# A change to a kernel

A Trainium2 kernel in Tile. Each change is traced through the code before it is run; then its result is given, and at the end why.

## The inputs

From the reference program:

~~~python
D_MODEL = 1024
BATCH = 1
SEQ = 256
DEPTH = 1
N_HEADS_ATT = 8
HEAD_DIM_ATT = 64
ATT_WIDTH = N_HEADS_ATT * HEAD_DIM_ATT
MOBA_BLOCK = 256
MOBA_TOPK = 3
MOBA_QCHUNK = 16
N_HEADS_RW = 8
HEAD_DIM_RW = 64
RW_WIDTH = N_HEADS_RW * HEAD_DIM_RW
DECAY_LORA = 64
ICLR_LORA = 64
VMIX_LORA = 32
RW_SHIFT_WIDTH = 3 * RW_WIDTH + DECAY_LORA + ICLR_LORA
IN_WIDTHS = (ATT_WIDTH, ATT_WIDTH, ATT_WIDTH, ATT_WIDTH, RW_SHIFT_WIDTH, RW_WIDTH, D_MODEL, D_MODEL)
D_IN = 4 * ATT_WIDTH + RW_SHIFT_WIDTH + RW_WIDTH + 2 * D_MODEL
RMS_EPS = 1e-6
GN_EPS = 64e-5
L2_EPS = 1e-12
NEG_INF = -1e30
kernel_name = "hybrid_moba_rwkv7_gated_block"
_drawn_inputs = setup_inputs
def setup_inputs(seed: int = 0) -> dict:
    key = jax.random.key(seed)
    ks = jax.random.split(key, 24)
    f32 = jnp.float32
    L, D, Lv = DEPTH, D_MODEL, DEPTH - 1
    def nrm(k, shape, scale):
        return jax.random.normal(k, shape, f32) * scale
    return {
        "x": nrm(ks[0], (BATCH, SEQ, D), 1.0),
        "norm_pre": 1.0 + nrm(ks[1], (L, D), 0.05),
        "norm_post": 1.0 + nrm(ks[2], (L, D), 0.05),
        "w_in": nrm(ks[3], (L, D, D_IN), D ** -0.5),
        "rw_mu": jax.random.uniform(ks[4], (L, RW_SHIFT_WIDTH), f32, 0.0, 1.0),
        "rw_w0": jax.random.uniform(ks[5], (L, RW_WIDTH), f32, -6.0, 0.5),
        "rw_w_up": nrm(ks[6], (L, DECAY_LORA, RW_WIDTH), 0.1 * DECAY_LORA ** -0.5),
        "rw_a0": nrm(ks[7], (L, RW_WIDTH), 0.5),
        "rw_a_up": nrm(ks[8], (L, ICLR_LORA, RW_WIDTH), 0.5 * ICLR_LORA ** -0.5),
        "rw_k_k": 0.85 + nrm(ks[9], (L, RW_WIDTH), 0.05),
        "rw_k_a": 1.0 + nrm(ks[10], (L, RW_WIDTH), 0.05),
        "rw_r_k": nrm(ks[11], (L, RW_WIDTH), 0.1),
        "rw_ln_g": 1.0 + nrm(ks[12], (L, RW_WIDTH), 0.05),
        "rw_ln_b": nrm(ks[13], (L, RW_WIDTH), 0.02),
        "rw_vmix_down": nrm(ks[14], (Lv, D, VMIX_LORA), D ** -0.5),
        "rw_vmix_mu": jax.random.uniform(ks[15], (Lv, VMIX_LORA), f32, 0.0, 1.0),
        "rw_vmix_up": nrm(ks[16], (Lv, VMIX_LORA, RW_WIDTH), 0.5 * VMIX_LORA ** -0.5),
        "rw_vmix0": nrm(ks[17], (Lv, RW_WIDTH), 0.5),
        "w_up_att": nrm(ks[18], (L, ATT_WIDTH, D), ATT_WIDTH ** -0.5),
        "w_up_rw": nrm(ks[19], (L, RW_WIDTH, D), RW_WIDTH ** -0.5),
        "w_out": nrm(ks[20], (L, D, D), D ** -0.5),
    }
def setup_inputs(seed=0):
    import zlib
    import numpy as np
    out = dict(_drawn_inputs(seed))
    spreads = {}
    factors = {'rw_w_up': 8.0, 'rw_ln_b': 4.428}
    for name, (base, spread) in spreads.items():
        noise = np.random.default_rng([zlib.crc32(name.encode()), seed]).standard_normal(out[name].shape)
        drawn = base * np.exp(spread * noise) if base else spread * noise
        out[name] = __import__('jax').numpy.asarray(drawn.astype(out[name].dtype))
    for name, factor in factors.items():
        out[name] = (out[name] * factor).astype(out[name].dtype)
    return out
~~~

## The kernel

This version passes the check below.

~~~python
from contextlib import ExitStack
import concourse.bass as bass
import concourse.tile as tile
from concourse import mybir
from concourse.masks import make_identity
from concourse._compat import with_exitstack
F32 = mybir.dt.float32
F32R = mybir.dt.float32r
I32 = mybir.dt.int32
AF = mybir.ActivationFunctionType
ALU = mybir.AluOpType
PSUM = bass.MemoryType.PSUM
DRAM = bass.MemoryType.DRAM
P = 128
T = 256
D = 1024
KD = D // P
NP = 4
C = 64
NCH = T // C
DECAY_SCALE = 0.6065306597126334
RMS_EPS = 1e-6
GN_EPS = 64e-5
BIG = 1e33
DMA_SLOTS, SUB_STEPS = 3, 2
LOOKAHEAD = 3
PV_NPRE, PV_MU, PV_W0, PV_A0, PV_KK, PV_KA, PV_RK, PV_LNG, PV_LNB = 0, 8, 21, 25, 29, 33, 37, 41, 45
PV_N = 49
@with_exitstack
def block_kernel(ctx: ExitStack, tc: tile.TileContext, x, wp, pv, lora, npost, out, dbg=None):
    nc = tc.nc
    const = ctx.enter_context(tc.tile_pool(name="const", bufs=1))
    wraw_p = ctx.enter_context(tc.tile_pool(name="wraw", bufs=4))
    whi_p = ctx.enter_context(tc.tile_pool(name="whi", bufs=3))
    wlo_p = ctx.enter_context(tc.tile_pool(name="wlo", bufs=3))
    tmp = ctx.enter_context(tc.tile_pool(name="tmp", bufs=2))
    ps_mm = ctx.enter_context(tc.tile_pool(name="ps_mm", bufs=3, space=PSUM))
    ps_sm = ctx.enter_context(tc.tile_pool(name="ps_sm", bufs=5, space=PSUM))
    dram = ctx.enter_context(tc.tile_pool(name="dscratch", bufs=1, space=DRAM))
    def mmps():
        return ps_mm.tile([P, 512], F32, name="mmps")
    def smps():
        return ps_sm.tile([P, 512], F32, name="smps")
    def ct(shape, name, dt=F32):
        return const.tile(shape, dt, name=name)
    def tt(shape, name, dt=F32, bufs=None):
        return tmp.tile(shape, dt, name=name, **({} if bufs is None else {"bufs": bufs}))
    def tg():
        return tmp.tile([P, T], F32, name="gen", bufs=10)
    def p4(ps):
        return ps[:, 0:NP * C].rearrange("p (q n) -> p q n", q=NP)
    nc.scalar.preload_act_table_set("sqrt_and_others")
    xt = [tt([P, D], "slot") for _ in range(2)]
    for i in range(2):
        nc.sync.dma_start(out=xt[i], in_=x[i * P:(i + 1) * P, :])
    pvt = ct([P, PV_N], "pvt")
    nc.scalar.dma_start(out=pvt, in_=pv)
    lor = ct([P, 512], "lor")
    def pvc(off, j):
        return pvt[:, off + j:off + j + 1]
    ident = ct([P, P], "ident")
    make_identity(nc, ident)
    eps_rms = ct([P, 1], "eps_rms")
    nc.gpsimd.memset(eps_rms, RMS_EPS)
    eps_gn = ct([P, 1], "eps_gn")
    nc.gpsimd.memset(eps_gn, GN_EPS)
    onesb = ct([P, P], "onesb")
    nc.gpsimd.memset(onesb, 0.0)
    nc.gpsimd.memset(onesb[0:64, 0:64], 1.0)
    nc.gpsimd.memset(onesb[64:128, 64:128], 1.0)
    cent = ct([P, 64], "cent")
    for h in range(2):
        nc.gpsimd.tensor_scalar(out=cent[64 * h:64 * h + 64, :], in0=ident[64 * h:64 * h + 64, 64 * h:64 * h + 64],
                                scalar1=1.0, scalar2=-1.0 / 64, op0=ALU.mult, op1=ALU.add)
    msk = ct([P, P], "msk")
    nc.gpsimd.memset(msk, 1.0)
    for h in range(2):
        nc.gpsimd.affine_select(out=msk[64 * h:64 * h + 64, 0:64], in_=msk[64 * h:64 * h + 64, 0:64], pattern=[[1, 64]],
                                compare_op=ALU.is_gt, fill=0.0, base=0, channel_multiplier=-1)
        nc.gpsimd.affine_select(out=msk[64 * h:64 * h + 64, 64:128], in_=msk[64 * h:64 * h + 64, 64:128], pattern=[[1, 64]],
                                compare_op=ALU.is_ge, fill=0.0, base=0, channel_multiplier=-1)
    rst = ct([P, T], "rst")
    nc.gpsimd.memset(rst, 1.0)
    nc.gpsimd.memset(rst.rearrange("p (c t) -> p c t", c=NCH)[:, :, 0:1], 0.0)
    dist = ct([P, T], "dist")
    nc.gpsimd.iota(dist, pattern=[[-1, T]], base=P, channel_multiplier=1, allow_small_or_imprecise_dtypes=True)
    nc.gpsimd.affine_select(out=dist, in_=dist, pattern=[[-1, T]], compare_op=ALU.is_ge, fill=BIG, base=P, channel_multiplier=1)
    qsc = ct([P, NP], "qsc")
    for h in range(8):
        nc.gpsimd.memset(qsc[64 * (h % 2):64 * (h % 2) + 64, h // 2:h // 2 + 1], -0.125 * 2.0 ** (h + 1))
    omu = ct([P, 13], "omu")
    nc.vector.tensor_scalar(out=omu, in0=pvt[:, PV_MU:PV_MU + 13], scalar1=-1.0, scalar2=1.0, op0=ALU.mult, op1=ALU.add)
    oka = ct([P, 4], "oka")
    nc.vector.tensor_scalar(out=oka, in0=pvt[:, PV_KA:PV_KA + 4], scalar1=-1.0, scalar2=1.0, op0=ALU.mult, op1=ALU.add)
    ready = []
    issued = [0]
    last_split = []
    def split_tiles(b):
        if b >= wp.shape[0] - 4:
            return last_split.pop(0)
        return whi_p.tile([P, 1024], F32R, name="whi"), wlo_p.tile([P, 1024], F32R, name="wlo")
    def wblock():
        while len(ready) < LOOKAHEAD and issued[0] < wp.shape[0]:
            raw = wraw_p.tile([P, 1024], F32, name="wraw")
            nc.sync.dma_start(out=raw, in_=wp[issued[0]])
            issued[0] += 1
            hi, lo = split_tiles(issued[0] - 1)
            n = 4 if issued[0] == 1 else 1
            for q in range(n):
                qs = slice(q * 1024 // n, (q + 1) * 1024 // n)
                nc.scalar.copy(out=hi[:, qs], in_=raw[:, qs])
                nc.vector.tensor_tensor(out=lo[:, qs], in0=raw[:, qs], in1=hi[:, qs], op=ALU.subtract)
            ready.append((hi, lo))
        return ready.pop(0)
    def mm3(o, lh, ll, rh, rl, first, last):
        nc.tensor.matmul(out=o, lhsT=lh, rhs=rh, start=first, stop=False)
        nc.tensor.matmul(out=o, lhsT=lh, rhs=rl, start=False, stop=False)
        nc.tensor.matmul(out=o, lhsT=ll, rhs=rh, start=False, stop=last)
    hh = ct([P, KD, T], "hh", F32R)
    hl = ct([P, KD, T], "hl", F32R)
    ss = ct([P, 4], "ss")
    rs = ct([P, 2], "rs")
    sq = [tt([P, NCH, P], "ar").rearrange("p a b -> p (a b)") for _ in range(2)]
    for i in range(2):
        nc.scalar.activation(out=sq[0], in_=xt[i][:, 0:512], func=AF.Square, accum_out=ss[:, 2 * i:2 * i + 1])
        nc.vector.scalar_tensor_tensor(out=sq[1], in0=xt[i][:, 512:D], scalar=1.0, in1=xt[i][:, 512:D], op0=ALU.mult, op1=ALU.mult,
                                       accum_out=ss[:, 2 * i + 1:2 * i + 2])
        nc.vector.tensor_tensor(out=rs[:, i:i + 1], in0=ss[:, 2 * i:2 * i + 1], in1=ss[:, 2 * i + 1:2 * i + 2], op=ALU.add)
        nc.scalar.activation(out=rs[:, i:i + 1], in_=rs[:, i:i + 1], func=AF.Sqrt, scale=1.0 / D, bias=eps_rms)
        nc.vector.reciprocal(out=rs[:, i:i + 1], in_=rs[:, i:i + 1])
    for j in range(0, KD, 2):
        cs_ = slice(j * P, (j + 2) * P)
        nc.scalar.activation(out=xt[0][:, cs_], in_=xt[0][:, cs_], func=AF.Copy if False else AF.Identity, scale=rs[:, 0:1])
        nc.vector.tensor_scalar(out=xt[1][:, cs_], in0=xt[1][:, cs_], scalar1=rs[:, 1:2], scalar2=None, op0=ALU.mult)
        for jj in (j, j + 1):
            ps = smps()
            for i in range(2):
                nc.tensor.transpose(out=ps[:, i * P:(i + 1) * P], in_=xt[i][:, jj * P:(jj + 1) * P], identity=ident)
            nc.scalar.activation(out=hh[:, jj, :], in_=ps[:, 0:T], func=AF.Identity, scale=pvc(PV_NPRE, jj))
            nc.vector.scalar_tensor_tensor(out=hl[:, jj, :], in0=ps[:, 0:T], scalar=pvc(PV_NPRE, jj), in1=hh[:, jj, :],
                                           op0=ALU.mult, op1=ALU.subtract)
    nc.scalar.dma_start(out=lor, in_=lora)
    def proj_tile():
        hi, lo = wblock()
        ps = mmps()
        for k in range(KD):
            mm3(ps[:, 0:T], hi[:, k * P:(k + 1) * P], lo[:, k * P:(k + 1) * P], hh[:, k, :], hl[:, k, :], k == 0, k == KD - 1)
        return ps[:, 0:T]
    def shift(ps, m, dst):
        nc.scalar.activation(out=dst, in_=ps, func=AF.Identity, scale=omu[:, m:m + 1])
        nc.vector.scalar_tensor_tensor(out=dst[:, 1:T], in0=ps[:, 0:T - 1], scalar=pvc(PV_MU, m), in1=dst[:, 1:T],
                                       op0=ALU.mult, op1=ALU.add)
    ARE = ct([P, NP, NCH, P], "ARE")
    ARO = ct([P, NP, NCH, P], "ARO")
    SCE = ct([P, NP, NCH, P], "SCE")
    SCO = ct([P, NP, NCH, P], "SCO")
    BK = ct([P, NP, NCH, 3 * C], "BK")
    BKt = ct([P, 3, 2, NP, C], "BKt")
    SVE = ct([P, NCH, NP, C], "SVE")
    SVO = ct([P, NCH, NP, C], "SVO")
    UVE = ct([P, NCH, NP, C], "UVE")
    UVO = ct([P, NCH, NP, C], "UVO")
    X64 = ct([P, NP, NCH, C], "X64")
    Gc = ct([P, NP, NCH, 1], "Gc")
    bonv = ct([P, NP, T], "bonv")
    gz = ct([P, NP, T], "gz")
    nc.gpsimd.memset(SVE[0:64, 0], 0.0)
    nc.gpsimd.memset(SVO[64:128, 0], 0.0)
    nc.gpsimd.memset(X64[32:64, :, :, 0:32], 0.0)
    nc.gpsimd.memset(X64[96:128, :, :, 0:32], 0.0)
    wda = ct([P, T], "wda")
    sgs, aas = [], []
    def c4(ap):
        return ap.rearrange("p (c t) -> p c t", c=NCH)
    def lora_phase():
        ps = proj_tile()
        shift(ps, 12, wda)
        nc.scalar.activation(out=wda[0:64, :], in_=wda[0:64, :], func=AF.Tanh)
        for p in range(NP):
            pl = smps()
            nc.tensor.matmul(out=pl[:, 0:T], lhsT=lor[0:64, p * P:(p + 1) * P], rhs=wda[0:64, :], start=True, stop=True)
            sg = tt([P, T], "sg", bufs=4)
            nc.scalar.activation(out=sg, in_=pl[:, 0:T], func=AF.Sigmoid, bias=pvc(PV_W0, p))
            pa = smps()
            nc.tensor.matmul(out=pa[:, 0:T], lhsT=lor[64:128, p * P:(p + 1) * P], rhs=wda[64:128, :], start=True, stop=True)
            aa = tt([P, T], "aa", bufs=4)
            nc.scalar.activation(out=aa, in_=pa[:, 0:T], func=AF.Sigmoid, bias=pvc(PV_A0, p))
            sgs.append(sg)
            aas.append(aa)
    ks, rs_, vs = [None] * NP, [None] * NP, [None] * NP
    def k_phase(p):
        ps = proj_tile()
        k = tt([P, T], "k")
        shift(ps, 4 + p, k)
        ks[p] = k
    def r_phase(p):
        ps = proj_tile()
        r = tt([P, T], "r")
        shift(ps, p, r)
        rs_[p] = r
    def v_phase(p):
        ps = proj_tile()
        v = tt([P, T], "v")
        shift(ps, 8 + p, v)
        vs[p] = v
    def pair_phase(p):
        cs = tg()
        nc.vector.tensor_tensor_scan(out=cs, data0=rst, data1=sgs[p], initial=0.0, op0=ALU.mult, op1=ALU.add)
        Gl = tt([P, NCH, C + 1], "Gl")
        nc.gpsimd.memset(Gl[:, :, 0:1], 1.0)
        nc.scalar.activation(out=Gl[:, :, 1:C + 1], in_=c4(cs), func=AF.Exp, scale=-DECAY_SCALE)
        nc.gpsimd.tensor_copy(out=Gc[:, p], in_=Gl[:, :, C:C + 1])
        gi = tg()
        nc.scalar.activation(out=gi, in_=cs, func=AF.Exp, scale=DECAY_SCALE)
        yield
        k2 = tg()
        nc.scalar.activation(out=k2, in_=ks[p], func=AF.Square, scale=pvc(PV_KK, p))
        pn = smps()
        nc.tensor.matmul(out=pn[:, 0:T], lhsT=onesb, rhs=k2, start=True, stop=True)
        rn = tg()
        nc.vector.tensor_scalar(out=rn, in0=pn[:, 0:T], scalar1=1e-24, scalar2=None, op0=ALU.max)
        nc.vector.reciprocal(out=rn, in_=rn)
        kap = tg()
        nc.scalar.activation(out=kap, in_=ks[p], func=AF.Identity, scale=pvc(PV_KK, p))
        km = tg()
        nc.scalar.activation(out=km, in_=aas[p], func=AF.Identity, scale=pvc(PV_KA, p), bias=oka[:, p:p + 1])
        nc.vector.tensor_tensor(out=km, in0=km, in1=ks[p], op=ALU.mult)
        yield
        ar = tt([P, NCH, P], "ar")
        nc.vector.scalar_tensor_tensor(out=ar[:, :, 0:C], in0=c4(kap), scalar=-1.0, in1=Gl[:, :, 0:C], op0=ALU.mult, op1=ALU.mult)
        nc.vector.tensor_tensor(out=ar[:, :, C:2 * C], in0=c4(rs_[p]), in1=Gl[:, :, 1:C + 1], op=ALU.mult)
        nc.sync.dma_start(out=ARE[0:64, p], in_=ar[0:64])
        nc.sync.dma_start(out=ARO[64:128, p], in_=ar[64:128])
        yield
        nc.vector.tensor_tensor(out=BK[:, p, :, C:2 * C], in0=c4(km), in1=c4(gi), op=ALU.mult)
        nc.vector.tensor_tensor(out=kap, in0=kap, in1=aas[p], op=ALU.mult)
        nc.vector.tensor_tensor(out=gi, in0=gi, in1=rn, op=ALU.mult)
        nc.vector.tensor_tensor(out=BK[:, p, :, 0:C], in0=c4(kap), in1=c4(gi), op=ALU.mult)
        nc.sync.dma_start(out=BK[64:128, p, :, 2 * C:3 * C], in_=BK[64:128, p, :, 0:C])
        yield
        rk = tg()
        nc.vector.scalar_tensor_tensor(out=rk, in0=rs_[p], scalar=pvc(PV_RK, p), in1=km, op0=ALU.mult, op1=ALU.mult)
        pb = smps()
        nc.tensor.matmul(out=pb[:, 0:T], lhsT=onesb, rhs=rk, start=True, stop=True)
        nc.vector.tensor_tensor(out=bonv[:, p, :], in0=pb[:, 0:T], in1=vs[p], op=ALU.mult)
        yield
        pvv = smps().rearrange("p (c n) -> p c n", c=8)
        for c in range(NCH):
            nc.tensor.matmul(out=pvv[64:128, c, :], lhsT=vs[p][0:64, c * C:(c + 1) * C], rhs=cent[0:64, :], start=True, stop=True)
            nc.tensor.matmul(out=pvv[0:64, c, :], lhsT=vs[p][64:128, c * C:(c + 1) * C], rhs=cent[64:128, :], start=True, stop=True)
        for sl, a, b in ((slice(64, 128), SVE, UVE), (slice(0, 64), SVO, UVO)):
            nc.scalar.copy(out=a[sl, :, p, :], in_=pvv[sl, 0:NCH, :])
            nc.sync.dma_start(out=b[sl, :, p, :], in_=a[sl, :, p, :])
        yield
        for h, kd, sct in ((0, ARE, SCE), (1, ARO, SCO)):
            bs = slice(64 * h, 64 * h + 64)
            kr = slice(64 - 64 * h, 128 - 64 * h)
            sc = smps().rearrange("p (c n) -> p c n", c=NCH)
            for c in range(NCH):
                nc.tensor.matmul(out=sc[:, c, :], lhsT=BK[bs, p, c, C * h:C * h + P], rhs=ar[bs, c, :], start=True, stop=True)
            nc.vector.tensor_tensor(out=sct[:, p], in0=sc, in1=msk.unsqueeze(1).broadcast_to([P, NCH, P]), op=ALU.mult)
            nc.sync.dma_start(out=kd[kr, p], in_=sct[kr, p])
            yield
    def bkt_phase(c):
        for h in range(2):
            sl = slice(64 * h, 64 * h + 64)
            ps = p4(smps())
            for p in range(NP):
                nc.tensor.transpose(out=ps[:, p, :], in_=BK[sl, p, c, C * h:C * h + P], identity=ident[sl, sl])
            nc.scalar.copy(out=BKt[:, c, h], in_=ps)
    def inverse_phase():
        dn = dram.tile([64, 32, 32], F32, name="dn")
        dx = dram.tile([64, 32, 32], F32, name="dx")
        dt_ = dram.tile([64, 32, 32], F32, name="dt")
        for q in range(4):
            o = 32 * (q % 2)
            nc.sync.dma_start(out=dn[16 * q:16 * q + 16].rearrange("b s t -> s b t"),
                              in_=[SCE, SCO][q // 2][32 * q:32 * q + 32, :, :, o:o + 32].rearrange("s p c t -> s (p c) t"))
        fl = tt([P, 32, 32], "slot")[0:64]
        nc.sync.dma_start(out=fl, in_=dn)
        tb = tt([P, 32, 32], "slot")[0:64]
        nc.gpsimd.memset(tb, 0.0)
        nc.gpsimd.memset(tb.rearrange("b s t -> b (s t)")[:, 0:1024:33], 1.0)
        for c in range(DMA_SLOTS):
            if c < NCH - 1:
                bkt_phase(c)
            yield
        for s in range(31):
            n = 31 - s
            pr = tg()[0:64, 0:n * (s + 1)].rearrange("b (t j) -> b t j", j=s + 1)
            nc.vector.tensor_tensor(out=pr, in0=fl[:, s, s + 1:32].unsqueeze(2).broadcast_to([64, n, s + 1]),
                                    in1=tb[:, s, 0:s + 1].unsqueeze(1).broadcast_to([64, n, s + 1]), op=ALU.mult)
            nc.vector.tensor_tensor(out=tb[:, s + 1:32, 0:s + 1], in0=tb[:, s + 1:32, 0:s + 1], in1=pr, op=ALU.add)
            if s % SUB_STEPS == SUB_STEPS - 1:
                yield
        xb = tt([P, 32, 32], "slot")[0:64]
        nc.scalar.copy(out=xb, in_=tb.rearrange("b t j -> b j t"))
        nc.scalar.dma_start(out=dx, in_=xb)
        nc.scalar.dma_start(out=dt_, in_=tb)
        for q in range(4):
            o = 32 * (q % 2)
            nc.scalar.dma_start(out=X64[32 * q:32 * q + 32, :, :, o:o + 32].rearrange("s p c t -> s (p c) t"),
                                in_=dx[16 * q:16 * q + 16].rearrange("b s t -> s b t"))
            if q % 2 == 0:
                nc.scalar.dma_start(out=X64[32 * q:32 * q + 32, :, :, 32:64].rearrange("s p c t -> s (p c) t"),
                                    in_=dt_[16 * q:16 * q + 16].rearrange("b s t -> s b t"))
        for _ in range(DMA_SLOTS):
            yield
        yps = smps().rearrange("p (q c n) -> p q c n", q=NP, c=NCH)
        for p in range(NP):
            for c in range(NCH):
                for r0 in (0, 64):
                    nc.tensor.matmul(out=yps[r0 + 32:r0 + 64, p, c, :], lhsT=[SCE, SCO][r0 // 64][r0:r0 + 32, p, c, 32:64], rhs=X64[r0:r0 + 32, p, c, 32:64],
                                     start=True, stop=True)
        ysb = tt([P, NP, NCH, 32], "ysb", bufs=1)
        nc.scalar.copy(out=ysb[32:64], in_=yps[32:64])
        nc.vector.tensor_copy(out=ysb[96:128], in_=yps[96:128])
        yield
        xps = smps().rearrange("p (q c n) -> p q c n", q=NP, c=NCH)
        for p in range(NP):
            for c in range(NCH):
                for r0 in (0, 64):
                    nc.tensor.matmul(out=xps[r0:r0 + 32, p, c, :], lhsT=ysb[r0 + 32:r0 + 64, p, c, :],
                                     rhs=X64[r0 + 32:r0 + 64, p, c, 32:64], start=True, stop=True)
        nc.scalar.copy(out=X64[0:32, :, :, 32:64], in_=xps[0:32])
        nc.vector.tensor_copy(out=X64[64:96, :, :, 32:64], in_=xps[64:96])
        yield
    EV = (slice(0, 64), ARE, SVE, UVE, SCE)
    OD = (slice(64, 128), ARO, SVO, UVO, SCO)
    def chunk_phase(c):
        w = p4(smps())
        for p in range(NP):
            for fs, AR, SV, UV, SC in (EV, OD):
                nc.tensor.matmul(out=w[fs, p, :], lhsT=AR[:, p, c, 0:C], rhs=SV[:, c, p, :], start=True, stop=True)
        wsb = p4(tg())
        nc.scalar.copy(out=wsb, in_=w)
        yield
        u = p4(smps())
        for p in range(NP):
            for fs, AR, SV, UV, SC in (EV, OD):
                nc.tensor.matmul(out=u[fs, p, :], lhsT=X64[fs, p, c, :], rhs=wsb[fs, p, :], start=True, stop=True)
        nc.scalar.copy(out=UVE[0:64, c], in_=u[0:64])
        nc.vector.tensor_copy(out=UVO[64:128, c], in_=u[64:128])
        yield
        if c < NCH - 1:
            s = p4(smps())
            for p in range(NP):
                for h, (fs, AR, SV, UV, SC) in enumerate((EV, OD)):
                    nc.tensor.matmul(out=s[fs, p, :], lhsT=BKt[:, c, h, p, :], rhs=UV[:, c, p, :], start=True, stop=True)
            for fs, AR, SV, UV, SC in (EV, OD):
                gc = Gc[fs, :, c, :].broadcast_to([64, NP, C])
                dst = SV[fs, c + 1]
                nc.vector.tensor_tensor(out=dst, in0=s[fs], in1=SV[fs, c], op=ALU.add)
                nc.vector.tensor_tensor(out=dst, in0=dst, in1=gc, op=ALU.mult)
        o = p4(smps())
        for p in range(NP):
            for fs, AR, SV, UV, SC in (EV, OD):
                nc.tensor.matmul(out=o[fs, p, :], lhsT=SV[:, c, p, :], rhs=AR[:, p, c, C:2 * C], start=True, stop=False)
                nc.tensor.matmul(out=o[fs, p, :], lhsT=UV[fs, c, p, :], rhs=SC[fs, p, c, C:2 * C], start=False, stop=True)
        osb, o2 = p4(tg()), p4(tg())
        nc.scalar.activation(out=o2, in_=o, func=AF.Square)
        nc.scalar.copy(out=osb, in_=o)
        tails.append((c, osb, o2))
        yield
    tails = []
    def norm_chunk(c, osb, o2):
        ts = slice(c * C, (c + 1) * C)
        vps = p4(smps())
        nc.tensor.matmul(out=vps, lhsT=onesb, rhs=o2, start=True, stop=True)
        rv = o2
        nc.scalar.activation(out=rv, in_=vps, func=AF.Sqrt, scale=1.0 / 64, bias=eps_gn)
        nc.vector.reciprocal(out=rv, in_=rv)
        nc.vector.tensor_tensor(out=osb, in0=osb, in1=rv, op=ALU.mult)
        nc.vector.tensor_tensor(out=osb, in0=osb, in1=gz[:, :, ts], op=ALU.mult)
        nc.vector.tensor_tensor(out=osb, in0=osb, in1=bonv[:, :, ts], op=ALU.add)
        split(osb, yb[0][:, :, ts], yb[1][:, :, ts])
    def norm_phase():
        while tails:
            norm_chunk(*tails.pop(0))
            yield
    qT = ct([P, NP, T], "qT")
    kT = ct([P, NP, T], "kT")
    vtk = ct([P, 2, 512], "vtk")
    yah = ct([P, NP, T], "yah", F32R)
    yal = ct([P, NP, T], "yal", F32R)
    def av_phase():
        pa = [mmps(), mmps()]
        for b in range(4):
            hi, lo = wblock()
            for i in range(2):
                for kk in range(2):
                    k = 2 * b + kk
                    ts = slice(i * P, (i + 1) * P)
                    wsl = slice(kk * 512, (kk + 1) * 512)
                    mm = [(hh, hi), (hl, hi), (hh, lo)]
                    for n, (a, w) in enumerate(mm):
                        nc.tensor.matmul(out=pa[i], lhsT=a[:, k, ts], rhs=w[:, wsl], start=(k == 0 and n == 0), stop=(k == KD - 1 and n == 2))
            if b < 3:
                yield
        for i in range(2):
            nc.scalar.copy(out=vtk[:, i, :], in_=pa[i])
        yield
    att_o = {}
    lgs, pts = {}, {}
    def att_scores(h):
        p, sl = h // 2, slice(64 * (h % 2), 64 * (h % 2) + 64)
        s = smps()
        nc.tensor.matmul(out=s[:, 0:P], lhsT=qT[sl, p, 0:P], rhs=kT[sl, p, 0:P], start=True, stop=True)
        nc.tensor.matmul(out=s[:, P:P + T], lhsT=qT[sl, p, P:T], rhs=kT[sl, p, :], start=True, stop=True)
        lg = tt([P, 384], "lg")
        mn = tt([P, 2], "mn", bufs=3)
        nc.vector.tensor_tensor_reduce(out=lg[:, 0:P], in0=s[:, 0:P], in1=dist[:, P:T], scale=1.0, scalar=3e38,
                                       op0=ALU.add, op1=ALU.min, accum_out=mn[:, 0:1])
        nc.vector.tensor_tensor_reduce(out=lg[:, P:P + T], in0=s[:, P:P + T], in1=dist, scale=1.0, scalar=3e38,
                                       op0=ALU.add, op1=ALU.min, accum_out=mn[:, 1:2])
        sl_ = 2.0 ** -(h + 1)
        nc.gpsimd.tensor_scalar(out=mn, in0=mn, scalar1=sl_, scalar2=None, op0=ALU.mult)
        l = tt([P, 2], "l", bufs=3)
        nc.scalar.activation(out=lg[:, 0:P], in_=lg[:, 0:P], func=AF.Exp, scale=-sl_, bias=mn[:, 0:1], accum_out=l[:, 0:1])
        nc.scalar.activation(out=lg[:, P:P + T], in_=lg[:, P:P + T], func=AF.Exp, scale=-sl_, bias=mn[:, 1:2], accum_out=l[:, 1:2])
        nc.vector.reciprocal(out=l, in_=l)
        nc.vector.tensor_scalar(out=lg[:, 0:P], in0=lg[:, 0:P], scalar1=l[:, 0:1], scalar2=None, op0=ALU.mult)
        nc.vector.tensor_scalar(out=lg[:, P:P + T], in0=lg[:, P:P + T], scalar1=l[:, 1:2], scalar2=None, op0=ALU.mult)
        lgs[h] = lg
    def att_transpose(h):
        tp = smps()
        for b in range(3):
            nc.tensor.transpose(out=tp[:, b * P:(b + 1) * P], in_=lgs[h][:, b * P:(b + 1) * P], identity=ident)
        pts[h] = tt([P, 384], "pt")
        nc.scalar.copy(out=pts[h], in_=tp[:, 0:384])
    def att_values(h):
        p, sl = h // 2, slice(64 * (h % 2), 64 * (h % 2) + 64)
        pt = pts[h]
        if h % 2 == 0:
            att_o[p] = smps()
        o = att_o[p]
        nc.tensor.matmul(out=o[sl, 0:T], lhsT=vtk[:, 0, h * 64:(h + 1) * 64], rhs=pt[:, 0:T], start=True, stop=False)
        nc.tensor.matmul(out=o[sl, P:T], lhsT=vtk[:, 1, h * 64:(h + 1) * 64], rhs=pt[:, T:384], start=False, stop=True)
        if h % 2 == 1:
            att_o[p] = tt([P, T], "sg", bufs=4)
            nc.scalar.copy(out=att_o[p], in_=o[:, 0:T])
    def att_phase():
        for h in range(10):
            if h < 8:
                att_scores(h)
            if 1 <= h < 9:
                att_transpose(h - 1)
            if h >= 2:
                att_values(h - 2)
            yield
    def silu(ps, sg):
        nc.scalar.activation(out=sg, in_=ps, func=AF.Sigmoid)
        nc.vector.tensor_tensor(out=sg, in0=ps, in1=sg, op=ALU.mult)
        return sg
    def split(src, hi, lo):
        nc.scalar.copy(out=hi, in_=src)
        nc.vector.tensor_tensor(out=lo, in0=src, in1=hi, op=ALU.subtract)
    uac = []
    yb, us = [], []
    def gate(dst):
        nc.scalar.activation(out=dst, in_=proj_tile(), func=AF.Sigmoid)
    def up_pair(j0, yh, yl, done):
        hi, lo = wblock()
        for j in range(2):
            ps = mmps()[:, 0:T]
            for k in range(NP):
                ws = slice((j * NP + k) * P, (j * NP + k + 1) * P)
                mm3(ps, hi[:, ws], lo[:, ws], yh[:, k, :], yl[:, k, :], k == 0, k == NP - 1)
            done(j0 + j, ps)
    def ua(j):
        return uac[j // NP][:, j % NP, :]
    grw = []
    def up_att_done(j, ps):
        nc.vector.tensor_tensor(out=ua(j), in0=ps, in1=ua(j), op=ALU.mult)
    def up_rw_done(j, ps):
        g = grw[0][:, j, :]
        nc.vector.tensor_tensor(out=g, in0=ps, in1=g, op=ALU.mult)
        nc.vector.tensor_tensor(out=g, in0=g, in1=ua(j), op=ALU.add)
        split(g, us[0][:, j, :], us[1][:, j, :])
    class Lane:
        def __init__(self):
            self.gens = []
        def step(self):
            n = 0
            while self.gens:
                g, rate = self.gens[0]
                if n >= rate:
                    return
                try:
                    next(g)
                    n += 1
                except StopIteration:
                    self.gens.pop(0)
        def drain(self):
            while self.gens:
                self.step()
    rw, att = Lane(), Lane()
    def main():
        lora_phase()
        yield
        for p in range(NP):
            k_phase(p)
            yield
            r_phase(p)
            yield
            v_phase(p)
            rw.gens.append((pair_phase(p), 2))
            yield
        rw.gens += [(inverse_phase(), 1)] + [(chunk_phase(c), 1) for c in range(NCH)] + [(norm_phase(), 1)]
        yield from av_phase()
        for p in range(NP):
            ps = proj_tile()
            nc.scalar.activation(out=qT[:, p, :], in_=ps, func=AF.Identity, scale=qsc[:, p:p + 1])
            yield
            ps = proj_tile()
            nc.scalar.copy(out=kT[:, p, :], in_=ps)
            if p == 0:
                att.gens.append((att_phase(), 1))
            yield
        for p in range(NP):
            at = att_o[p]
            nc.vector.tensor_tensor(out=at, in0=at, in1=silu(proj_tile(), tg()), op=ALU.mult)
            split(at, yah[:, p, :], yal[:, p, :])
            yield
        for p in range(NP):
            z = silu(proj_tile(), tg())
            nc.scalar.activation(out=gz[:, p, :], in_=z, func=AF.Identity, scale=pvc(PV_LNG, p))
            nc.vector.scalar_tensor_tensor(out=bonv[:, p, :], in0=bonv[:, p, :], scalar=pvc(PV_LNB, p), in1=z, op0=ALU.add, op1=ALU.mult)
            yield
        att.drain()
        yb.extend([tt([P, NP, T], "slot", F32R) for _ in range(2)])
        uac.extend([ct([P, NP, T], "qT"), ct([P, NP, T], "kT")])
        for j in range(0, KD, 2):
            for n in range(2):
                gate(ua(j + n))
                yield
            up_pair(j, yah, yal, up_att_done)
            yield
        grw.append(ct([P, 3, NCH, T], "BK").rearrange("p a c t -> p (a c) t"))
        for j in range(KD):
            gate(grw[0][:, j, :])
            yield
        rw.drain()
        us.extend([ct([P, KD, T], "ARE", F32R), ct([P, KD, T], "ARO", F32R)])
        for j in range(0, KD, 2):
            up_pair(j, yb[0], yb[1], up_rw_done)
            yield
    for _ in main():
        for lane in (rw, att):
            lane.step()
    uh, ul = us
    res = [ct([P, D], "SVE"), ct([P, D], "SVO")]
    for i in range(2):
        nc.sync.dma_start(out=res[i], in_=x[i * P:(i + 1) * P, :])
    npo = ct([P, D], "X64")
    nc.gpsimd.dma_start(out=npo, in_=npost.partition_broadcast(P))
    yall = ct([P, 2, D], "SCE")
    lt = [ct([P, 2, D], n, F32R) for n in ("hh", "hl", "SCO")] + [ct([P, 1, D], n, F32R) for n in ("qT", "kT")]
    last_split.extend([(lt[0][:, 0], lt[2][:, 0]), (lt[0][:, 1], lt[2][:, 1]), (lt[1][:, 0], lt[3][:, 0]), (lt[1][:, 1], lt[4][:, 0])])
    sso = ct([P, 2, 3], "sso")
    def out_mm(ps, b, hi, lo, i, c0, n):
        ts = slice(i * P, (i + 1) * P)
        for kk in range(2):
            k = 2 * b + kk
            wsl = slice(kk * 512 + c0, kk * 512 + c0 + n)
            for m, (a, w) in enumerate([(uh, hi), (ul, hi), (uh, lo)]):
                nc.tensor.matmul(out=ps, lhsT=a[:, k, ts], rhs=w[:, wsl], start=(k == 0 and m == 0), stop=(k == KD - 1 and m == 2))
    def collect(ps, i, c0, n, s):
        junk = tt([P, 512], "ar")[:, 0:n]
        nc.scalar.activation(out=junk, in_=ps, func=AF.Square, accum_out=sso[:, i, s:s + 1])
        nc.vector.tensor_tensor(out=yall[:, i, c0:c0 + n], in0=ps, in1=npo[:, c0:c0 + n], op=ALU.mult)
    def finish(i, parts):
        r = tt([P, 1], "rfin")
        nc.vector.tensor_reduce(out=r, in_=sso[:, i, 0:parts], op=ALU.add, axis=mybir.AxisListType.X)
        nc.scalar.activation(out=r, in_=r, func=AF.Sqrt, scale=1.0 / D, bias=eps_rms)
        nc.vector.reciprocal(out=r, in_=r)
        for n in range(2):
            cs_ = slice(n * 512, (n + 1) * 512)
            nc.vector.scalar_tensor_tensor(out=yall[:, i, cs_], in0=yall[:, i, cs_], scalar=r, in1=res[i][:, cs_], op0=ALU.mult, op1=ALU.add)
            (nc.sync if n == 0 else nc.scalar).dma_start(out=out[i * P:(i + 1) * P, cs_], in_=yall[:, i, cs_])
    py = [mmps(), mmps()]
    for b in range(4):
        hi, lo = wblock()
        for i in range(2):
            out_mm(py[i], b, hi, lo, i, 0, 512)
    for i in range(2):
        collect(py[i], i, 0, 512, 0)
    blocks = [wblock() for _ in range(4)]
    ps = mmps()
    for b in range(4):
        out_mm(ps, b, *blocks[b], 0, 0, 512)
    collect(ps, 0, 512, 512, 1)
    finish(0, 2)
    for q in range(2):
        ps = mmps()[:, 0:T]
        for b in range(4):
            out_mm(ps, b, *blocks[b], 1, q * T, T)
        collect(ps, 1, 512 + q * T, T, 1 + q)
    finish(1, 3)
    if dbg is not None:
        dbg(nc, locals())
def pack(inputs):
    import numpy as np
    a = {k: np.asarray(v) for k, v in inputs.items()}
    w = a["w_in"][0].reshape(KD, P, -1)
    feat = lambda c0: w[:, :, c0:c0 + P].transpose(1, 0, 2).reshape(P, 1024)
    wide = lambda m, c0, b: m[2 * b:2 * b + 2, :, c0:c0 + 512].transpose(1, 0, 2).reshape(P, 1024)
    blocks = [feat(2048 + 1536)]
    for p in range(NP):
        for c0 in (2048 + 512, 2048, 2048 + 1024):
            blocks.append(feat(c0 + p * P))
    blocks += [wide(w, 1024, b) for b in range(4)]
    for p in range(NP):
        for c0 in (0, 512):
            blocks.append(feat(c0 + p * P))
    for c0 in (1536, 3712):
        for p in range(NP):
            blocks.append(feat(c0 + p * P))
    ups = []
    for n in ("w_up_att", "w_up_rw"):
        u = a[n][0].reshape(NP, P, KD, P)
        ups.append([u[:, :, j:j + 2].transpose(1, 2, 0, 3).reshape(P, 1024) for j in range(0, KD, 2)])
    for j in range(0, KD, 2):
        blocks += [feat(4224 + (j + n) * P) for n in range(2)]
        blocks.append(ups[0][j // 2])
    blocks += [feat(5248 + j * P) for j in range(KD)] + ups[1]
    wo = a["w_out"][0].reshape(KD, P, D)
    blocks += [wide(wo, n * 512, b) for n in range(2) for b in range(4)]
    wp = np.stack(blocks)
    cols = [a[n][0].reshape(-1, P) for n in ("norm_pre", "rw_mu", "rw_w0", "rw_a0", "rw_k_k", "rw_k_a", "rw_r_k", "rw_ln_g", "rw_ln_b")]
    pv = np.concatenate(cols, axis=0).T
    return {
        "x": a["x"][0],
        "wp": wp,
        "pv": np.ascontiguousarray(pv),
        "lora": np.concatenate([a["rw_w_up"][0], a["rw_a_up"][0]], axis=0),
        "npost": a["norm_post"][0],
    }
def kernel(**inputs):
    import concourse.bacc as _bacc
    from concourse.bass_utils import run_bass_kernel_spmd as _run
    nc = _bacc.Bacc("TRN2", target_bir_lowering=False, num_devices=1)
    arrays, args = {}, []
    for name, a in pack(inputs).items():
        arrays[f"in_{name}_dram"] = a
        args.append(nc.dram_tensor(f"in_{name}_dram", a.shape, mybir.dt.from_np(a.dtype), kind="ExternalInput").ap())
    out = nc.dram_tensor("out_0_dram", (T, D), F32, kind="ExternalOutput").ap()
    with tile.TileContext(nc) as tc:
        block_kernel(tc, *args, out)
    r = _run(nc, [arrays], core_ids=[0])
    return r.results[0]["out_0_dram"].reshape(1, T, D)
~~~

## The check

Each version is built for the chip and then run in the instruction-level simulator with its race detector on. The run must end, and the outputs must be finite and agree with the reference within bounds. A version can fail by a data race, a semaphore race, a deadlock, NaN or inf, wrong values, a read of memory that it has not written, or a refusal by the build. The simulator fills memory that was never written with NaN and refuses most reads of bytes that still belong to an earlier tile. Tile gives a tile its slot at its first write; tiles of one tag take their slots in the order in which the code first writes them, while other ready work may be reordered; a deadlock over slots is found when the kernel is built.

## Change 1, to the kernel above

~~~diff
--- before.py
+++ after.py
@@ -22,7 +22,7 @@
 RMS_EPS = 1e-6
 GN_EPS = 64e-5
 BIG = 1e33
-DMA_SLOTS, SUB_STEPS = 3, 2
+DMA_SLOTS, SUB_STEPS = 2, 3
 LOOKAHEAD = 3
 PV_NPRE, PV_MU, PV_W0, PV_A0, PV_KK, PV_KA, PV_RK, PV_LNG, PV_LNB = 0, 8, 21, 25, 29, 33, 37, 41, 45
 PV_N = 49
~~~

### Trace

1. One hunk. `DMA_SLOTS, SUB_STEPS = 3, 2` becomes `2, 3`. Both names are used only inside `inverse_phase`:
   - `for c in range(DMA_SLOTS)`, which holds the `bkt_phase(c)` calls
   - `if s % SUB_STEPS == SUB_STEPS - 1: yield`
   - `for _ in range(DMA_SLOTS): yield`

   No shape or pool size changes. The touched state is `BKt`, plus the trace order of rw lane work against main and att, under tags `gen`, `slot`, `smps` and `BK`.

2. `SUB_STEPS`. With 2, the 31 trips yield at s = 1, 3, ..., 29, which is 15 yields. With 3 they yield at s = 2, 5, ..., 29, which is 10. The arithmetic per trip (`pr`, then `tb` accumulate) is unchanged, and s = 30 runs without a yield in both cases. The values of `tb` do not depend on it.

3. Lane timing. Question: does the faster rw lane reach `norm_chunk` before `yb` and `gz` exist? Numbering main's yields:
   - lora is 1, and the k, r, v yields run 2 to 13
   - `av_phase` is 14 to 17, q and k are 18 to 25
   - attention gates are 26 to 29, z gates are 30 to 33
   - `yb.extend` follows 33, the up pairs are 34 to 45, and `grw` follows 45 with 46 to 53

   Each `pair_phase` has 8 yields at rate 2, so four steps. Started at 4, the four pairs end at 19, and the inverse starts at 20.

4. Inverse yields were 3 + 15 + 3 + 1 + 1 = 23 (20 to 42) and become 2 + 10 + 2 + 1 + 1 = 16 (20 to 35). The chunks, three yields each, move from 43 to 54 to 36 to 47. `norm_phase` moves from 55, inside the drain, to 48. `yb` exists from 33 on and `gz` is complete by 33, so `split(osb, yb[0][:, :, ts], ...)` indexes a filled list. That ordering suspicion closes.

5. Slots.
   - In tag `slot`, `xb` is now first written at step 32 and `yb` at 48, so the first-write order xt, fl, tb, xb, yb stands.
   - In tag `gen`, `tails` holds two tiles per chunk, eight at most, plus one `wsb`, within 10 buffers. The `silu` tiles of main end at 33, before the first chunk at 36. The `pr` tiles between 21 and 31 are short-lived beside them.
   - `grw` takes tag `BK` after 45. The last reader of `BK` is `bkt_phase`, now at 20 and 21.

   No slot cycle is formed.

6. The shorter second wait, `for _ in range(DMA_SLOTS): yield`, sits between the DMAs into `X64` and the matmuls reading it. A yield is only trace order. The matmuls read the same tile the DMAs write, so Tile's tracked dependency supplies the semaphore wait. Losing one yield removes no ordering.

7. The first loop is different, because it also does work:
   `for c in range(DMA_SLOTS): if c < NCH - 1: bkt_phase(c)`.
   With NCH = 4 the guard admits c = 0, 1, 2. Before, `range(3)` gave 0, 1, 2 and all three were called. Now `range(2)` gives 0 and 1, and c = 2 is never reached.

8. Question: is index 2 of `BKt` written elsewhere? The tile is `ct([P, 3, 2, NP, C], "BKt")`. Its only write is `nc.scalar.copy(out=BKt[:, c, h], in_=ps)` in `bkt_phase`, and `bkt_phase` has this single call site. There is no memset on `BKt`. So `BKt[:, 2]`, for both h, 2 × 4 × 64 fp32 per partition, has no writer.

9. Question: is it read? `chunk_phase(c)` has `if c < NCH - 1:` and then `lhsT=BKt[:, c, h, p, :]`.
   - c = 0 reads slab 0, written.
   - c = 1 reads slab 1, written.
   - c = 2 passes the guard, 2 < 3, and its first matmul takes `BKt[:, 2, 0, 0, :]`, unwritten, as stationary operand.
   - c = 3 skips the block.

   The tile has its own tag with bufs=1 in `const`, so no earlier tile of that tag filled those bytes. The simulator holds NaN there.

10. Consequence if execution went on: `s` becomes NaN, then `SV[fs, 3]`, then chunk 3's `w` and `o`, and rows 192 to 255 of the output. The NaN is downstream of the unwritten read.

11. Weighing. Scheduling, slots and index order all hold. The missing third `bkt_phase` call is certain on every schedule, as chunk 2 must run. The first fault to be met is forecast as the matmul's read of the never-written `BKt[:, 2]`. NaN in the state and output is its later symptom.

Verdict before the run: it reads memory that it has not written, or goes out of bounds (chance of passing: 2 in 100).

### Result

The version read memory that it had not written, or went out of bounds.

~~~text
RuntimeError: Attempt to read data for sbuf tensor BKt_199 (id: 32) accessed memory that's uninitialized
~~~

## Trying a fix

Steps 7 to 9 found this fault: the message's `BKt_199` is the tile `BKt`, whose slab 2 is read uninitialized by `chunk_phase(2)`. A repair must call `bkt_phase` for all `NCH - 1` slabs; doing so inside the same loop keeps both new constants and its two yields.

~~~diff
--- before.py
+++ after.py
@@ -283,6 +283,6 @@
         nc.gpsimd.memset(tb.rearrange("b s t -> b (s t)")[:, 0:1024:33], 1.0)
         for c in range(DMA_SLOTS):
-            if c < NCH - 1:
-                bkt_phase(c)
+            for b in range(c, NCH - 1, DMA_SLOTS):
+                bkt_phase(b)
             yield
         for s in range(31):
~~~

With `DMA_SLOTS` at 2, the inner range gives 0 and 2, then 1, so every slab is written once before any chunk reads it. Step 20 now takes four `smps` tiles instead of two, each freed by its own copy, beside attention's held tile, in five buffers. `BK` is still last read before `grw` takes its slot. The earlier chunks and `norm_phase` remain the unproven part, though steps 4 and 5 hold. Chance of passing: 94 in 100.

The patched version passed the check.

The run confirms that filling all three slabs cures the fault; the patched version was not run on a chip. Both constants stay, and no order is added beyond the tracked data dependencies; slab 2 moves into the first turn. The forecast's "attention's held tile" is false for step 20: `att_phase` starts at 19, so `att_values(0)` takes it at 21. Its "steps 4 and 5 hold" is too broad as well: step 5 dates the `pr` tiles one step early, as told below, though its slot finding stands. A separate loop over `range(NCH - 1)` would also do.

## Why change 1 failed

The deciding rule, that a version can fail by a read of memory that it has not written, is the check's own and shows in the message. The message gives the tensor, not the slab or the instruction; that chunk 2's matmul is the refused read is the code's evidence, and the passing run agrees with it. Before the change these lines were protected by `DMA_SLOTS` being 3 alone, which happened to equal `NCH - 1`.

A chip would be harmed too (not run): the code has leftover SBUF bytes as stationary weights, which enter `SV[fs, 3]` and then chunk 3's output.

The trace in hindsight. Steps 7 to 9 decided it, and they hold. One small count is false and does not bear on the cause: step 5 puts the `pr` tiles "between 21 and 31". Steps 20 and 21 hold the `bkt_phase` calls, so they fall in 22 to 32, s = 30 included. Step 4's "43 to 54" for the passing kernel's chunks holds as lane steps: main's last yield before `rw.drain()` is 53, so step 54, the twelfth chunk yield, is the drain's first. The counts of 23 and 16 inverse yields and of 36 to 47 for the chunks hold too.

The failing version got past the build, where a slot deadlock is found, so step 5's finding of no slot cycle is borne out. The patched version keeps the same yields and passes, which bears out steps 3 to 6 on the faster lane and the shorter second wait. What would follow the refused read is not shown. No step rested on left-out lines.

To carry over. When a constant that looks like pacing changes, check every loop it bounds for real work inside: here `range(DMA_SLOTS)` also had to cover the `NCH - 1` slabs of `BKt` that `chunk_phase` reads.
